# A change to a kernel

A Trainium2 kernel in raw Bass. Each change is traced through the code before it is run; then its result is given, and at the end why.

## The inputs

From the reference program:

~~~python
D_MODEL = 1024
BATCH = 1
SEQ = 512
DEPTH = 1
GDN_HEADS = 4
GDN_HEAD_DIM = 128
GDN_WIDTH = GDN_HEADS * GDN_HEAD_DIM
CONV_WIDTH = 4
CHUNK = 64
SWA_HEADS = 8
SWA_HEAD_DIM = 64
SWA_WIDTH = SWA_HEADS * SWA_HEAD_DIM
DILATED_CONFIGS = ((128, 1), (512, 4), (2048, 16))
BAND_BLOCK = 128
MIX_WIDTH = GDN_WIDTH + SWA_WIDTH
IN_SIZES = (3 * GDN_WIDTH, GDN_WIDTH, GDN_HEADS, GDN_HEADS, SWA_WIDTH, SWA_WIDTH, SWA_WIDTH)
IN_COLS = sum(IN_SIZES)
IN_SPLITS = tuple(int(c) for c in np.cumsum(IN_SIZES)[:-1])
D_FF = 2816
FFN_CONV_WIDTH = 3
RMS_EPS = 1e-6
L2_EPS = 1e-6
SSM_GROUP = 16
SSM_STATE = 64
SSM_WIDTH = D_MODEL // 2
SSM_GROUPS = SSM_WIDTH // SSM_GROUP
HEAD_DIM = 64
N_HEADS = D_MODEL // HEAD_DIM
N_KV = N_HEADS // 4
HPG = N_HEADS // N_KV
ATTN_WIDTH = N_HEADS * HEAD_DIM
KV_WIDTH = N_KV * HEAD_DIM
CMP_BLOCK = 32
CMP_STRIDE = 16
CMP_HIDDEN = 4 * HEAD_DIM
SLC_BLOCK = 64
SLC_TOPK = 16
WINDOW = 512
Q_CHUNK = 64
FORCED_SCORE = 1e4
N_GROUPS = 4
EPS = 1e-6
def setup_inputs(seed=0):
    out = dict(first_inputs(seed))
    for name, value in second_inputs(seed + 1).items():
        if name != "x":
            out[name + "_2"] = value
    return out
def setup_inputs(seed=0):
    import zlib
    import numpy as np
    out = dict(_drawn_inputs(seed))
    spreads = {}
    factors = {'ln1': 2.932,
     'gdn_norm': 5.278,
     'ln2': 3.687,
     'ada_b_2': 3.891,
     'norm1_g_2': 8.0,
     'ssm_lam_re_2': 8.0,
     'ssm_lam_im_2': 5.3,
     'ssm_log_dt_2': 5.835,
     'ssm_b_re_2': 7.019,
     'ssm_b_im_2': 7.405,
     'ssm_c_re_2': 8.0,
     'ssm_c_im_2': 7.351,
     'nsa_cmp_pos_2': 8.0,
     'norm2_g_2': 3.656,
     'moe_b_group_2': 8.0,
     'moe_b_expert_2': 8.0,
     'final_g_2': 2.786}
    for name, (base, spread) in spreads.items():
        noise = np.random.default_rng([zlib.crc32(name.encode()), seed]).standard_normal(out[name].shape)
        drawn = base * np.exp(spread * noise) if base else spread * noise
        out[name] = __import__('jax').numpy.asarray(drawn.astype(out[name].dtype))
    for name, factor in factors.items():
        out[name] = (out[name] * factor).astype(out[name].dtype)
    return out
~~~

## The kernel

This version passes the check below. Parts that the changes do not touch are left out, as marked.

~~~python
import math
from contextlib import ExitStack
from dataclasses import dataclass
import numpy as np
import concourse.bass as bass
from concourse import mybir
F32 = mybir.dt.float32
ALU = mybir.AluOpType
ACT = mybir.ActivationFunctionType
AX = mybir.AxisListType.X
NEG = -1e30
U32 = mybir.dt.uint32
# ... lines 13 to 21 left out
BASE = 40856
HX_END = BASE + 8192
def layout(items):
    at, n = {}, 0
    for name, *shape in items:
        w = int(np.prod(shape))
        at[name] = (n, shape)
# ... lines 29 to 33 left out
COLS_ITEMS = [("ln1", 8), ("ln2", 8), ("n1", 8), ("n2", 8), ("cqkv", 4, 12), ("gdn", 1), ("fconv", 3, 22),
              ("adab", 48), ("c", 8), ("lre", 32), ("lim", 32), ("ldt", 32), ("dskip", 4), ("pos", 2, 16),
              ("alog", 4), ("dtb", 4), ("rb", 36), ("wba", 8, 8), ("wng", 8, 48), ("wr", 8, 36),
# ... lines 37 to 76 left out
    def up(self, name, *key, by=1):
        self.n[name] = self.n.get(name, 0) + by
        self.value[(name, *key)] = self.n[name]
        return self.sem(name), by
    def at(self, name, *key):
        return self.sem(name), 1 if self.counted is None else self.counted[0][(name, *key)]
    def bank_now(self, *key):
        return self.ps[:, self.place[key], :]
    def bank(self, *key):
        return self.ps[:, 0 if self.counted is None else self.counted[1][key], :]
# ... lines 87 to 114 left out
class Memory:
    def __init__(self, nc, ctx):
        self.nc, self.ctx, self.n = nc, ctx, 0
        self.A = ctx.enter_context(nc.sbuf_tensor("arena", [128, BASE], F32))
# ... lines 119 to 131 left out
        self.plain, self.plain_at = self.upper(upper, "plain", [128, ARENA - BASE], F32), BASE
# ... lines 133 to 152 left out
        self.plain, self.plain_at = self.upper(upper, "plain", [128, ARENA - BASE], F32), BASE
# ... lines 154 to 158 left out
    def at(self, o, *shape):
        n = math.prod(shape)
        if o < BASE:
            assert o + n <= BASE, (o, n)
            ap = self.A[:, o:o + n]
        else:
            ap = self.plain[:, o - self.plain_at:o - self.plain_at + n]
        if len(shape) == 2:
            ap = ap.rearrange("p (a b) -> p a b", a=shape[0])
        elif len(shape) == 3:
            ap = ap.rearrange("p (a b c) -> p a b c", a=shape[0], b=shape[1])
        return ap
    def new(self, *shape):
        n = math.prod(shape)
        if self.top < BASE < self.top + n:
            self.top = self.plain_at
        o = self.top
        self.top += n
        assert self.top <= ARENA, self.top
        return self.at(o, *shape)
    def common(self):
# ... lines 180 to 189 left out
        self.C = {n: part(self.col, COLS_AT, n) for n, *_ in COLS_ITEMS}
        self.ident, self.ones = self.K["ident"], self.K["ones"]
        self.K["iota32"], self.K["iota16"] = self.K["iota"][:, 0:32], self.K["iota"][:, 0:16]
        self.rs_tmp = self.new(64)
        small = self.new(8)
        self.ss, self.r4, self.r8 = small[:, 0:4], small[:, 4:8], small
        self.sums = self.rs_tmp[:, 8:24].rearrange("p (h n) -> p h n", h=2)
        self.mod, self.cs, self.sc1, self.sc2 = self.new(48), self.new(8), self.new(8), self.new(8)
        self.pbase = self.top
    def project_views(self):
# ... lines 200 to 208 left out
        self.bb = self.new(128)
# ... lines 210 to 215 left out
    def swa_views(self):
# ... lines 217 to 219 left out
        self.swa_scr = self.top
        self.new(3584 + 12 * 16)
        self.rden = self.new(2, 8)
        self.swa_P = [self.at(self.swa_scr + 512 * i, 512) for i in range(4)] + self.swa_more[0:2]
        self.swa_T = [self.at(self.swa_scr + 2048 + 512 * i, 512) for i in range(3)] + self.swa_more[2:]
        self.swa_st = self.at(self.swa_scr + 3584, 2, 32)
# ... lines 226 to 236 stand in the diff
        self.dl, self.al, self.gm = self.new(8, 4), self.new(4), self.new(4, 2, 4)
        self.gjunk = [self.new(512), self.at(o + 4096, 512)]
        self.lgt = self.bb[:, 0:32]
        self.top = o_c + 6144
        self.KT, self.BT, self.QT, self.DT = (self.new(4, 512) for _ in range(4))
        assert self.at(self.top, 128).offset == self.bb.offset
        self.Ke, self.O = self.at(BASE, 4, 512), self.at(BASE + 2048, 4, 512)
        self.mt, self.Kd = self.O, self.yT[:, 0:4, :]
        self.PT, self.WT = self.BT, self.QT
        self.S, self.vn, self.Sd = [self.X[:, i, :] for i in range(2)], self.X[:, 2, :], self.X[:, 3, :]
    def ffn_views(self):
        self.top = p = self.pbase
# ... lines 249 to 330 left out
    def moe_views(self):
        p, o, new = self.pbase, self.o_att, self.new
# ... lines 333 to 358 left out
        assert self.top <= BASE
        self.top = BASE
# ... lines 361 to 378 left out
    return ap.rearrange("p (h d) -> p h d", h=4)
def fl2(ap):
    return ap.rearrange("p a b -> p (a b)")
H4 = [slice(128 * h, 128 * h + 128) for h in range(4)]
H64 = [slice(0, 64), slice(64, 128)]
# ... lines 384 to 390 stand in the diff
    j = i - lag
    return j // 8 if j >= 7 and j % 8 == 7 else None
@dataclass
class Chunk:
    name: str
# ... lines 396 to 522 left out
def act_program(nc, m, s, p, I):
    a, at, up = nc.scalar, s.at, s.up
    K, C = m.K, m.C
    func = a.activation
    def copy(dst, src, scale=1.0):
        return func(dst, src, ACT.Copy, scale=scale)
    def fence(i):
        a.drain().then_inc(*up("fence_act", i))
        a.wait_ge(*at("fence_pe", i))
        a.wait_ge(*at("fence_dve", i))
        a.wait_ge(*at("fence_pool", i))
# ... lines 534 to 536 left out
    def hi_of(c, k, kind, src):
# ... lines 538 to 540 left out
        copy(m.units[c.part][:, u % 4, 0, :], src).then_inc(*up("gemm_act", "hi", c.part, u))
# ... lines 542 to 558 left out
    def first_gemm(name, n, dst, x, r, hx_hi, ahead=3):
# ... lines 560 to 562 left out
        for t in (2, 3):
            copy(dst[:, t, 0:512], x[:, t, 0:512], r[:, t:t + 1]).then_inc(*up("norm_act", "scaled", n, 0, t))
# ... lines 565 to 570 left out
    def gemm(name, before=None, between=None):
# ... lines 572 to 586 left out
    def narrow(name, n, w, part):
# ... lines 588 to 590 left out
        copy(m.units[part][:, u % 4, 0, 0:8 * n], w.rearrange("p k n -> p (k n)")).then_inc(*up("gemm_act", "nhi", name))
    def item(name, i):
        c = p.chunks[name]
        b = s.bank(c.acc, i)
        if name in GU:
            f = 2 * int(name[2:]) + i % 2
            if i < 2:
# ... lines 598 to 600 left out
                copy(m.fpad[f % 2][:, 2:514], b).then_inc(*up("gemm_act", "fpad", f))
# ... lines 602 to 608 left out
        if name in ("w_in0", "w_in1", "w_in2"):
# ... lines 610 to 612 left out
            copy(m.cpad[f % 2][:, 3:515], b).then_inc(*up("gemm_act", "pad", f))
# ... lines 614 to 619 left out
        elif name == "w_in4":
            copy(m.qbT[:, i, :], b).then_inc(*up("gemm_act", "qb", i))
        elif name == "w_in6":
            copy(m.vb[:, i, :], b).then_inc(*up("gemm_act", "vb", i))
        elif name in ("w2_0", "w2_1"):
            if i % 2 == 0:
                f = 4 * int(name[-1]) + i
                copy(m.qT[:, f, :], b).then_inc(*up("gemm_act", "q2", f))
        elif name == "w2_2":
            dst = (m.kc2, m.vc2)[i // 2]
            for half in range(2):
                copy(dst[0:64, 2 * (i % 2) + half, :], b[H64[half], :]).then_inc(*up("gemm_act", "kvc", i))
        elif name == "w2_4":
            copy(m.vsw[:, i, :], b).then_inc(*up("gemm_act", "vsw", i))
        elif name == "w2_5":
            if i % 2 == 0:
                copy(m.uT[:, i, :], b).then_inc(*up("gemm_act", "u2", i))
# ... lines 637 to 646 left out
    def attention(kind, np_, branches, P, T, st, dst):
        nu = 8 * np_
        for i in range(nu + 14):
            j = i - 3
            if 0 <= j < nu:
# ... lines 652 to 654 left out
                func(P[j % 6][:, 0:n], P[j % 6][:, 0:n], ACT.Exp, bias=st[:, 0, j:j + 1], scale=-1.0,
                     accum_out=st[:, 1, c:c + 1]).then_inc(*up(kind + "_act", "exp", j))
            j = i - 6
            if 0 <= j < nu:
# ... lines 659 to 662 left out
                copy(T[j % 4][:, 0:n], s.bank(kind, "pt", j)[:, 0:n]).then_inc(*up(kind + "_act", "pt", j))
            pr = done_of(i, 13)
            if pr is not None and pr % branches == branches - 1:
                pr //= branches
                a.wait_ge(*at(kind + "_pe", "T", pr))
                copy(dst[:, pr, :], s.bank(kind, "T", pr)).then_inc(*up(kind + "_act", "T", pr))
            yield
    TWOPI, QUARTER = 6.283185, 1.5707963
    def ssm_exp():
        func(m.prm[:, 0, :], C["ldt"], ACT.Exp).then_inc(*up("ssm_act", "dt"))
        a.wait_ge(*at("ssm_dve", "rates"))
        mag = m.mag.rearrange("p l g -> p (l g)")
        func(mag, mag, ACT.Exp).then_inc(*up("ssm_act", "mag"))
    def ssm_sin():
        a.wait_ge(*at("ssm_dve", "lags"))
        for i in range(2):
            ang = m.ang[:, i].rearrange("p l g -> p (l g)")
            func(ang, ang, ACT.Sin, scale=TWOPI, bias=(0.0, QUARTER)[i]).then_inc(*up("ssm_act", "lags"))
    def ssm_turns():
        a.wait_ge(*at("ssm_dve", "rot", 3))
        for i in range(2):
            rot = m.rot[i].rearrange("p g c -> p (g c)")
            func(rot, rot, ACT.Sin, scale=TWOPI, bias=(QUARTER, 0.0)[i]).then_inc(*up("ssm_act", "rot"))
    def ssm():
# ... lines 687 to 690 left out
        for f in range(4):
            for step in range(28):
                yield
                if step in (1, 3):
# ... lines 695 to 698 left out
                    copy(m.Ut[0:64, :, 4 * h:4 * h + 4, :],
                         s.bank("ssm", "u", f, h)[0:64, :].rearrange("p (j g i) -> p g j i", j=4, g=8)
                         ).then_inc(*up("ssm_act", "u", f, h))
                if step == 5:
                    a.wait_ge(*at("ssm_pe", "uG", f))
                    copy(m.uG.rearrange("p g n -> p (g n)"), s.bank("ssm", "uG", f)).then_inc(*up("ssm_act", "uG", f))
                if step in (7, 9):
                    h = step // 2 - 3
                    a.wait_ge(*at("ssm_pe", "min", f, h))
                    copy(m.minT[:, 4 * h:4 * h + 4, :].rearrange("p g n -> p (g n)"),
                         s.bank("ssm", "min", f, h)).then_inc(*up("ssm_act", "min", f, h))
                if step == 11:
                    a.wait_ge(*at("ssm_pe", "v", f))
                    copy(m.vS, s.bank("ssm", "v", f)).then_inc(*up("ssm_act", "v", f))
                if step in (15, 17):
# ... lines 714 to 717 left out
                    copy(m.G[0:16, 4 * h:4 * h + 4, :].rearrange("p g n -> p (g n)"),
                         s.bank("ssm", "G", f, h)[0:16, :]).then_inc(*up("ssm_act", "G", f, h))
                if step in (23, 25):
                    h = step // 2 - 11
                    a.wait_ge(*at("ssm_pe", "y", f, h))
                    copy(m.Yt[0:64, :, 4 * h:4 * h + 4, :].rearrange("p j g o -> p g j o"),
                         s.bank("ssm", "y", f, h)[0:64, :].rearrange("p (g j o) -> p g j o", g=4, j=8)
                         ).then_inc(*up("ssm_act", "y", f, h))
    def row_of(key, half):
        a.wait_ge(*at("row_pe", key, half))
        copy(m.grow[:, 512 * half:512 * half + 512], s.bank("row", key, half)).then_inc(*up("row_act", key, half))
    def router_T(h, t):
        a.wait_ge(*at("rx_pe", "xt", h, t))
        copy(m.x4T[h][t], s.bank("rx", h, t)).then_inc(*up("rx_act", "xt", h, t))
# ... lines 732 to 736 left out
    func(m.rs_tmp[:, 63:64], m.cpad[0][:, 0:1], ACT.Sqrt)
# ... lines 738 to 740 left out
    root("ln1", m.r4, m.rs_tmp[:, 0:4])
    a.wait_ge(*at("dma_ln"))
    def hx_hi(f):
        a.wait_ge(*at("norm_pe", "xt", "ln1", f))
        copy(m.hx["in"][:, 0, f, :], s.bank("hx", "ln1", f), C["ln1"][:, f:f + 1]).then_inc(*up("norm_act", "hi", "ln1", f))
# ... lines 746 to 752 left out
    narrow("wba", 8, C["wba"], "in")
    for i in range(4):
        item("w_in6", i)
    fence(0)
    g = m.g
    G3 = lambda i: g[:, i, :].rearrange("p (t h) -> p t h", t=4)
# ... lines 759 to 772 stand in the diff
                func(g[:, 5, :], g[:, 5, :], ACT.Exp).then_inc(*up("gdn_act", "egl"))
                func(g[:, 3, :], g[:, 2, :], ACT.Exp).then_inc(*up("gdn_act", "eg"))
            t, n = GDN_TURN.get(i - 1, (0, 0))
            if n == 2:
                a.wait_ge(*at("gdn_pe", "qkv", t, 2))
                a.wait_ge(*at("gdn_dve", "beta"))
# ... lines 779 to 804 stand in the diff
            if lv:
                a.wait_ge(*at("gdn_pe", "dX", lv - 1, t))
            copy(m.Y[:, t, :], s.bank("gdn", "Y", lv, t)).then_inc(*up("gdn_act", "Y", lv, t))
    for t in range(4):
        a.wait_ge(*at("gdn_pe", "U", t))
        copy(m.U[:, t, :], s.bank("gdn", "U", t)).then_inc(*up("gdn_act", "U", t))
    for c in range(8):
        t, rows = c // 2, H64[c % 2]
        a.wait_ge(*at("gdn_pe", "o", c))
        copy(m.O[rows, t, :], s.bank("gdn", "o", c)[rows, :]).then_inc(*up("gdn_act", "O", c))
        if c % 2:
            a.wait_ge(*at("gdn_act", "O", c))
            for h in range(4):
                func(m.Y[:, t, H4[h]], m.O[:, t, H4[h]], ACT.Square,
                     accum_out=g[:, 1, 4 * t + h:4 * t + h + 1]).then_inc(*up("gdn_act", "osq", t, h))
    root("go", g[:, 1, :], m.rs_tmp[:, 0:16])
    for f in (0, 2):
        a.wait_ge(*at("gdn_pe", "yT", f))
        copy(m.yT[:, f, :], s.bank("gdn", "yT", f), C["gdn"][:, 0:1]).then_inc(*up("gdn_act", "yT", f))
    fence(9)
# ... lines 825 to 836 left out
    root("ln2", m.r4, m.rs_tmp[:, 0:4])
    def hx_hi(f):
        a.wait_ge(*at("norm_pe", "xt", "ln2", f))
        copy(m.hx["mid"][:, 0, f, :], s.bank("hx", "ln2", f), C["ln2"][:, f:f + 1]).then_inc(*up("norm_act", "hi", "ln2", f))
    first_gemm("gu0", "ln2", m.xs1, m.x, m.r4, hx_hi)
    func(m.cs, C["c"], ACT.Silu).then_inc(*up("ada_act"))
# ... lines 843 to 845 left out
    for c, name in enumerate(DOWN):
        def between(k):
            if c == 4:
                t, j = divmod(k, 2)
# ... lines 850 to 855 left out
    func(m.rs_tmp[:, 63:64], ones1, ACT.Sqrt)
# ... lines 857 to 864 left out
    root("n1", m.r8, m.rs_tmp[:, 0:8])
    def hx_hi(f):
        a.wait_ge(*at("norm_dve", "copied", "n1", f))
        copy(m.hx["mid"][:, 0, f, :], m.hx_tmp1[f % 4]).then_inc(*up("norm_act", "hi", "n1", f))
    first_gemm("w2_0", "n1", m.x, m.xl, m.r8, hx_hi)
    for c, name in enumerate(W2):
        def between(k):
            if c == 1 and k in (0, 1, 6, 7):
                t = k % 4 if k < 2 else k - 4
                xt = m.xl[:, t, :]
                copy(xt, xt, m.r4[:, t:t + 1]).then_inc(*up("norm_act", "xb", t))
# ... lines 876 to 882 left out
    narrow("wng", 48, C["wng"], "mid")
# ... lines 884 to 888 left out
    fence(13)
# ... lines 890 to 898 left out
    def cmp_exp(t):
        Sf = m.cp[t % 2].rearrange("p a b -> p (a b)")
        a.wait_ge(*at("cmp_dve", "s", t, 1))
        func(Sf, Sf, ACT.Exp, scale=0.125).then_inc(*up("cmp_act", "exp", t))
    def cmp_pt(t):
# ... lines 904 to 906 left out
        copy(m.cpt[t % 2], s.bank("cmp", "pt", t)).then_inc(*up("cmp_act", "pt", t))
# ... lines 908 to 912 left out
    fence(15)
    run(attention("nsa", 16, 2, m.nsa_P, m.nsa_T, m.nsa_st, m.attT), ssm())
    fence(16)
# ... lines 916 to 927 left out
    func(m.rs_tmp[:, 63:64], ones1, ACT.Sqrt)
# ... lines 929 to 941 left out
    root("n2", m.r4, m.rs_tmp[:, 0:4])
    func(m.rs_tmp[:, 63:64], ones1, ACT.Exp)
    a.wait_ge(*at("route", "gsub"))
    func(m.ge, m.ge, ACT.Exp).then_inc(*up("route_act", "gexp"))
    for t in range(4):
        copy(m.xs5[:, t, :], m.x4[:, t, :], m.r4[:, t:t + 1]).then_inc(*up("norm_act", "scaled", "n2", t))
# ... lines 948 to 950 left out
    func(m.rt[:, 4, :], m.rt[:, 4, :], ACT.Exp).then_inc(*up("route_act", "eexp"))
    a.wait_ge(*at("dma_xs"))
    def tokens(key, xT, i):
# ... lines 954 to 958 left out
        for f in range(4, 8):
            ins = func(xT[:, f, :], s.bank("moe", key, i, 1)[:, H4[f - 4]], ACT.Identity,
                       bias=m.mod[:, 24 + f:25 + f], scale=m.sc2[:, f:f + 1])
        ins.then_inc(*up("moe_act", key, i))
    def more_hidden(d):
# ... lines 964 to 966 left out
        copy(fl2(m.aTd), s.bank("moe", "aTd", d)[:, 0:256]).then_inc(*up("moe_act", "aTd", d))
# ... lines 968 to 987 left out
    func(m.rs_tmp[:, 63:64], ones1, ACT.Sqrt)
# ... lines 989 to 1001 left out
    root("fg", m.r4, m.rs_tmp[:, 0:4])
    a.wait_ge(*at("norm_dve", "rstd", "fg"))
    a.wait_ge(*at("fin_dve", "fg"))
    copy(m.x4[:, 0, :], m.x4[:, 0, :], m.r4[:, 0:1]).then_inc(*up("fin_act", "out", 0))
def dve_program(nc, m, s, p):
    v, at, up = nc.vector, s.at, s.up
    K, C, ident, ones = m.K, m.C, m.ident, m.ones
# ... lines 1009 to 1011 left out
    def fence(i):
        v.drain().then_inc(*up("fence_dve", i))
        v.wait_ge(*at("fence_pe", i))
        v.wait_ge(*at("fence_act", i))
        v.wait_ge(*at("fence_pool", i))
    def rstd(n, r, ss, width):
        k = r.shape[-1]
        mean, q = m.rs_tmp[:, 0:k], m.rs_tmp[:, 32:32 + k]
# ... lines 1020 to 1022 left out
        ch = Chain(v, s, "norm_dve")
# ... lines 1024 to 1029 left out
    def first_lo(name, n, part, scale, ahead):
        H = m.hx[part]
        for f in range(8):
            v.wait_ge(*at("norm_act", "hi", n, f))
            stt(H[:, 1, f, :], s.bank("hx", n, f), scale[:, f:f + 1], H[:, 0, f, :].bitcast(F32), MUL,
# ... lines 1035 to 1045 left out
    def lo_of(c, k, kind, src):
        u = p.unit[c.name, k, kind]
        v.wait_ge(*at("gemm_act", "hi", c.part, u))
        U = m.units[c.part]
        tt(U[:, u % 4, 1, :], src, U[:, u % 4, 0, :].bitcast(F32), SUB).then_inc(*up("gemm_dve", "lo", c.part, u))
    def gemm(name, before=None, between=None):
# ... lines 1052 to 1062 left out
    def narrow(name, n, w, part, tmp):
        u = p.unit[name] % 4
        U = m.units[part]
        v.wait_ge(*at("gemm_act", "nhi", name))
        tt(U[:, u, 1, 0:8 * n], w.rearrange("p k n -> p (k n)"), U[:, u, 0, 0:8 * n].bitcast(F32),
# ... lines 1068 to 1070 left out
    def item(name, i):
# ... lines 1072 to 1074 left out
        if name in GU:
            f = 2 * int(name[2:]) + i % 2
            acc, pad = m.facc[f % 2], m.fpad[f % 2]
            if i < 2:
                v.wait_ge(*at("gemm_act", "fpad", f))
                for j in range(3):
                    wj = C["fconv"][:, j, f:f + 1]
# ... lines 1082 to 1090 left out
        elif name in ("w_in0", "w_in1", "w_in2"):
# ... lines 1092 to 1096 left out
            for j in range(4):
                wj = C["cqkv"][:, j, f:f + 1]
# ... lines 1099 to 1170 left out
        ch = Chain(v, s, "swa_dve")
# ... lines 1172 to 1177 left out
    def nsa_finish(n, o, den):
        pr, br = divmod(n, 2)
        h0 = 8 * (pr // 4) + pr % 4
        ch = Chain(v, s, "nsa_dve")
# ... lines 1182 to 1189 left out
    def ssm_lags():
        ch = Chain(v, s, "ssm_dve")
# ... lines 1192 to 1195 left out
        ch(tt(q(1), C["lre"], q(0), MUL))
        ch(tt(m.mag, lag, bc(q(1).unsqueeze(1), 9, 32), MUL), "rates")
        ch(tt(q(2), C["lim"], q(0), MUL))
# ... lines 1199 to 1207 left out
        ch = Chain(v, s, "ssm_dve")
# ... lines 1209 to 1214 left out
    def ssm_tables():
        ch = Chain(v, s, "ssm_dve")
        q = lambda i: m.prm[:, i, :]
        are, aim, den, cr, ci, a1, a2 = [q(i) for i in range(5, 12)]
        lre, lim, sn, cs = C["lre"], C["lim"], m.ang[:, 0], m.ang[:, 1]
# ... lines 1220 to 1254 left out
    def ssm():
        ch = Chain(v, s, "ssm_dve")
# ... lines 1257 to 1262 left out
        for f in range(4):
# ... lines 1264 to 1269 left out
            for step in range(28):
# ... lines 1271 to 1311 left out
                if step == 27:
                    v.wait_ge(*at("ssm_pe", "out", f))
                    u = m.uT[:, f, :].rearrange("p (c j) -> p c j", j=8)
                    stt(u, u, C["dskip"][:, f:f + 1], s.bank("ssm", "out", f).rearrange("p (j c) -> p c j", j=8), MUL,
# ... lines 1316 to 1331 left out
    first_lo("w_in0", "ln1", "in", C["ln1"], 0)
# ... lines 1333 to 1342 left out
    narrow("wba", 8, C["wba"], "in", m.ba_tmp)
    v.wait_ge(*at("gemm_pe", "rows", "wba"))
    v.tensor_copy(m.bb[:, 0:32], s.bank("rows", "wba")[:, 0:32]).then_inc(*up("gemm_dve", "rows", "wba"))
    fence(0)
    g = m.g
    G3 = lambda i: g[:, i, :].rearrange("p (t h) -> p t h", t=4)
    def gdn_front():
        ch = Chain(v, s, "gdn_dve")
        lb = m.lgt.rearrange("p (t c) -> p t c", t=4)
        w1, w2 = G3(10), G3(11)
        v.wait_ge(*at("gemm_dve", "rows", "wba"))
# ... lines 1354 to 1362 stand in the diff
                for c in range(2):
                    ins = ts(m.gm[:, :, c, :], G3(1), K["blk"][:, 64 * c:64 * c + 1], None, MUL)
# ... lines 1365 to 1371 stand in the diff
                ch(v.tensor_copy(g[:, 4, :], b[:, 16:32]), "gcopy")
                ch(tt(g[:, 5, :], g[:, 4, :], g[:, 2, :], SUB))
                ch(ts(g[:, 5, :], g[:, 5, :], 0.0, None, ALU.min), "gdiff")
                ts(g[:, 12, :], g[:, 2, :], -1.0, None, MUL).then_inc(*up("gdn_dve", "ngc"))
            t, n = GDN_TURN.get(i - 1, (0, 2))
            if n < 2:
                b = s.bank("gdn", "qkv", t, n)
                v.wait_ge(*at("gdn_pe", "qkv", t, n))
                rows = (m.qt, m.kt)[n][:, t, :]
# ... lines 1381 to 1391 stand in the diff
                ch(tt(g[:, 10, :], g[:, 7, :], g[:, 5, :], MUL))
                ch(tt(g[:, 11, :], g[:, 6, :], g[:, 3, :], MUL), "facs")
                for t in range(2):
                    yield
                    factors(t)
    def factors(t):
        for n, (src, fi) in enumerate(((m.kt, 7), (m.kt, 8), (m.qt, 6))):
            if t >= 2:
                v.wait_ge(*at("gdn_pe", "op", t - 2, n))
            tt(m.gtmp[(4 * t + n) % 8], hv(src[:, t, :]), fac(fi, t), MUL).then_inc(*up("gdn_dve", "op", t, n))
    fac = lambda i, t: bc(g[:, i, 4 * t:4 * t + 4].unsqueeze(2), 4, 128)
# ... lines 1403 to 1415 stand in the diff
        tt(m.AT[:, t, :], s.bank("gdn", "kk", t), m.X[:, t, :], MUL).then_inc(*up("gdn_dve", "AT", t))
        v.wait_ge(*at("gdn_pe", "kq", t))
        tt(m.PT[:, t, :], s.bank("gdn", "kq", t), m.X[:, t, :], MUL).then_inc(*up("gdn_dve", "PT", t))
# ... lines 1419 to 1426 stand in the diff
                v.wait_ge(*at("gdn_pe", "dX", lv, t))
                tt(m.X[:, t, :], m.X[:, t, :], s.bank("gdn", "dX", lv, t), SUB).then_inc(*up("gdn_dve", "Xn", lv, t))
            v.wait_ge(*at("gdn_pe", "dXT", lv, t))
            tt(m.XT[:, t, :], m.XT[:, t, :], s.bank("gdn", "dXT", lv, t), SUB).then_inc(*up("gdn_dve", "XT", lv, t))
    v.wait_ge(*at("gdn_pe", "Y", 4, 3))
    v.memset(m.S[0], 0.0).then_inc(*up("gdn_dve", "S", 0))
    for t in range(4):
        v.wait_ge(*at("gdn_pe", "W", t))
        ts(m.WT[:, t, :], s.bank("gdn", "W", t), -1.0, None, MUL).then_inc(*up("gdn_dve", "W", t))
    for c in range(8):
        t, rows = c // 2, H64[c % 2]
        S = m.S[c % 2]
        v.wait_ge(*at("gdn_pe", "ws", c))
        v.wait_ge(*at("gdn_act", "U", t))
        tt(m.vn[rows, :], s.bank("gdn", "ws", c)[rows, :], m.U[rows, t, :], ADD).then_inc(*up("gdn_dve", "vn", c))
        if c < 7:
            tt(hv(m.Sd), hv(S), bc(m.dl[:, c, :].unsqueeze(2), 4, 128), MUL).then_inc(*up("gdn_dve", "Sd", c))
            v.wait_ge(*at("gdn_pe", "dS", c))
            v.wait_ge(*at("gdn_dve", "Sd", c))
            tt(m.S[1 - c % 2], m.Sd, s.bank("gdn", "dS", c), ADD).then_inc(*up("gdn_dve", "S", c + 1))
    v.wait_ge(*at("gdn_act", "osq", 3, 3))
    rstd("go", g[:, 1, :], g[:, 1, :], 128.0)
    for t in range(4):
        v.wait_ge(*at("gdn_pool", "oz", t))
        tt(hv(m.O[:, t, :]), hv(m.O[:, t, :]), fac(1, t), MUL).then_inc(*up("gdn_dve", "on", t))
    for f in (1, 3):
        v.wait_ge(*at("gdn_pe", "yT", f))
        ts(m.yT[:, f, :], s.bank("gdn", "yT", f), C["gdn"][:, 0:1], None, MUL).then_inc(*up("gdn_dve", "yT", f))
    fence(9)
# ... lines 1456 to 1461 left out
    ch = Chain(v, s, "norm_dve")
# ... lines 1463 to 1466 left out
    first_lo("gu0", "ln2", "mid", C["ln2"], 2)
# ... lines 1468 to 1485 left out
    def ada_add(c):
        v.wait_ge(*at("ada_pe", c))
        tt(m.mod[:, 4 * c:4 * c + 4], s.bank("ada", c)[:, 0:4], C["adab"][:, 4 * c:4 * c + 4],
# ... lines 1489 to 1502 left out
    for c, name in enumerate(DOWN):
        def between(k):
# ... lines 1505 to 1510 left out
            if c == 5 and k == 4:
                v.wait_ge(*at("gemm_dve", "mod", 11))
                stt(m.sc1, m.mod[:, 8:16], 1.0, C["n1"], ADD, MUL)
                stt(m.sc2, m.mod[:, 32:40], 1.0, C["n2"], ADD, MUL).then_inc(*up("norm_dve", "sc"))
# ... lines 1515 to 1523 left out
    ch = Chain(v, s, "norm_dve")
    mean, q = m.rs_tmp[:, 0:8], m.rs_tmp[:, 32:40]
# ... lines 1526 to 1548 left out
    def windows(kv, parts):
        src = (m.kc2, m.vc2)[kv]
        for i in parts:
            view = bass.AP(src.tensor, src.offset + 8 * i, [list(src.ap[0]), [2, 4], [512, 4], [16, 31]])
            tt(m.win[kv][:, 4 * i:4 * i + 4, :].rearrange("p l (g n) -> p l g n", g=4), view,
               bc(C["pos"][:, kv, 4 * i:4 * i + 4].unsqueeze(2).unsqueeze(3), 4, 4, 31), ADD).then_inc(*up("cmp_dve", "win", kv, i))
# ... lines 1555 to 1562 left out
    narrow("wng", 48, C["wng"], "mid", m.ng_tmp)
    for i in range(4):
        item("w2_5", i)
    fence(13)
# ... lines 1567 to 1579 left out
    ch = Chain(v, s, "cmp_dve")
# ... lines 1581 to 1616 left out
    fence(15)
    run(attention("nsa", 16, lambda i: K["cb"], m.nsa_P, m.nsa_st, nsa_finish), ssm())
    fence(16)
    for half in range(2):
        row_of("g1", m.mod[:, 16:24], m.diag1, half)
    tt(m.wr_b, C["wr"], bc(m.mod[:, 24:32].unsqueeze(2), 8, 36), MUL).then_inc(*up("row_dve", "wr_b"))
    tt(C["wr"], C["wr"], bc(m.sc2.unsqueeze(2), 8, 36), MUL).then_inc(*up("rx_dve", "wr"))
    for c, name in enumerate(MERGE):
        gemm(name, MERGE[c - 1] if c else None)
        if c == 0:
            v.wait_ge(*at("row_pe", "wr_c"))
            tt(m.wr_c, s.bank("wr_c")[:, 0:36], C["rb"], ADD).then_inc(*up("row_dve", "wr_c"))
# ... lines 1629 to 1649 left out
    ch = Chain(v, s, "norm_dve")
# ... lines 1651 to 1698 left out
    ch = Chain(v, s, "fin_dve")
# ... lines 1700 to 1713 left out
    at, up, K = s.at, s.up, m.K
# ... lines 1715 to 1717 left out
    ch = Chain(v, s, "route")
# ... lines 1719 to 1801 left out
def pool_program(nc, m, s, p, I):
    g, at, up = nc.gpsimd, s.at, s.up
    K = m.K
    tt, ts = g.tensor_tensor, g.tensor_scalar
    SUB, ADD, MUL = ALU.subtract, ALU.add, ALU.mult
    def fence(i):
        g.drain().then_inc(*up("fence_pool", i))
        g.wait_ge(*at("fence_pe", i))
        g.wait_ge(*at("fence_act", i))
        g.wait_ge(*at("fence_dve", i))
    fill = Chain(g, s, "fill_pool")
    def gemm(name):
        c = p.chunks[name]
        U = m.units[c.part]
        for k in range(1, c.kn, 2):
            u = p.unit[name, k, "w"]
            g.wait_ge(*at("gemm_act", "hi", c.part, u))
            tt(U[:, u % 4, 1, :], c.w[:, k, :], U[:, u % 4, 0, :].bitcast(F32),
               SUB).then_inc(*up("gemm_pool", "lo", c.part, u))
    def attention():
        for n in range(16):
            pr = n // 2
            dst = m.att[:, :, H128(pr)].rearrange("p t (a d) -> p t a d", a=2)
            g.wait_ge(*at("nsa_dve", "out", n))
            if n % 2:
                g.wait_ge(*at("nsa_pool", "fin", n - 1))
            fin = m.fin[n % 2].rearrange("p (a t d) -> p a t d", a=2, t=4)
            for a in range(2):
# ... lines 1830 to 1842 stand in the diff
                g.wait_ge(*at("gdn_pe", "Y", lv - 1, t))
            else:
                g.wait_ge(*at("gdn_dve", "AT", t))
            tt(hv(m.mt[:, t, :]), hv(m.AT[:, t, :]), bc(K["mb"][:, lv, :].unsqueeze(1), 4, 128),
               MUL).then_inc(*up("gdn_pool", "mt", lv, t))
        for t in range(4):
            if lv == 0:
                tt(hv(m.Ke[:, t, :]), hv(m.kt[:, t, :]), fac(9, t), MUL).then_inc(*up("gdn_pool", "Ke", t))
            if lv == 1:
                tt(hv(m.Kd[:, t, :]), hv(m.kt[:, t, :]), fac(10, t), MUL).then_inc(*up("gdn_pool", "Kd", t))
    for t in range(4):
        g.wait_ge(*at("gdn_act", "osq", t, 3))
        tt(m.O[:, t, :], m.O[:, t, :], m.z[:, t, :], MUL).then_inc(*up("gdn_pool", "oz", t))
    fence(9)
    for name in GU:
        gemm(name)
    fence(13)
    fence(15)
# ... lines 1861 to 1863 left out
    fence(16)
# ... lines 1865 to 1930 left out
def pe_program(nc, m, s, p):
    pe, at, up = nc.tensor, s.at, s.up
    K, C, ident, ones = m.K, m.C, m.ident, m.ones
# ... lines 1934 to 1942 left out
    def fence(i):
        pe.drain().then_inc(*up("fence_pe", i))
        pe.wait_ge(*at("fence_act", i))
        pe.wait_ge(*at("fence_dve", i))
        pe.wait_ge(*at("fence_pool", i))
# ... lines 1948 to 1966 left out
    def gemm(name, hx=None, ahead=None):
        c = p.chunks[name]
        U = m.units[c.part]
# ... lines 1970 to 1973 left out
        for k in range(c.kn):
# ... lines 1975 to 1977 left out
            wh, wl = U[:, wu % 4, 0, :], U[:, wu % 4, 1, :]
            pe.wait_ge(*at("gemm_pool" if c.lo[k % 2] == "G" else "gemm_dve", "lo", c.part, wu))
            if c.act is None:
                wait_hx(hx[0], k)
                ah, al = m.hx[hx[1]][:, 0, k, :], m.hx[hx[1]][:, 1, k, :]
            else:
                au = p.unit[name, k, "a"]
                pe.wait_ge(*at("gemm_dve", "lo", c.part, au))
                ah, al = U[:, au % 4, 0, :], U[:, au % 4, 1, :]
            sh, sl, mh, ml = (ah, al, wh, wl) if c.tokens else (wh, wl, ah, al)
# ... lines 1988 to 1996 left out
    def narrow(name, n, tmp, hx):
        U, u = m.units[p_part[name]], p.unit[name] % 4
        H = m.hx[hx[1]]
        hi, lo = U[:, u, 0, 0:8 * n], U[:, u, 1, 0:8 * n]
# ... lines 2001 to 2051 left out
    def ssm():
        def bank(key, *until):
            return take(("ssm", *key), until, among=(7,))
        for _ in range(LEAD):
            yield
        for f in range(4):
            uj = m.uT[:, f, :].rearrange("p (c j) -> p j c", j=8)
            for step in range(28):
# ... lines 2060 to 2107 left out
                                        m.CA[:, n, 1:9, :].rearrange("p l i -> p (l i)"), start=False, stop=True)
                    ins.then_inc(*up("ssm_pe", "y", f, h))
                if step == 26:
                    b = bank(("out", f), "ssm_dve", "out", f)
                    pe.wait_ge(*at("ssm_act", "y", f, 1))
                    for j in range(8):
# ... lines 2114 to 2122 stand in the diff
                pe.matmul(b[:, 16:32], K["blk"], m.g[:, 1, :], start=True, stop=True)
                pe.matmul(b[:, 32:64], ones, m.gm.rearrange("p t c h -> p (t c h)"), start=True,
                          stop=True).then_inc(*up("gdn_pe", "g"))
            if i in GDN_TURN:
                t, n = GDN_TURN[i]
                b = take(("gdn", "qkv", t, n), ("gdn_act" if n == 2 else "gdn_dve", "qkv", t, n), among=(7,))
                for h in range(4):
                    ins = tp(b[:, H4[h]], m.cT[:, 4 * n + h, H4[t]])
                ins.then_inc(*up("gdn_pe", "qkv", t, n))
    def first_X(t):
        b = take(("gdn", "X", t), ("gdn_act", "X", t))
        pe.wait_ge(*at("gdn_dve", "XT0", t))
        for q in H4:
            ins = tp(b[:, q], m.XT[:, t, q])
        ins.then_inc(*up("gdn_pe", "X", t))
# ... lines 2138 to 2146 left out
                  [values(m.vsw, 4 * br + 2 * (h // 4) + i) for i in range(2)]) for h in range(8) for br in range(2)]
    pe.wait_ge(*at("dma_id"))
    first_gemm("w_in0", "ln1", m.x0, False, "in")
    for name in WIN[1:]:
        gemm(name, ("ln1", "in"))
    narrow("wba", 8, m.ba_tmp, ("ln1", "in"))
# ... lines 2153 to 2171 stand in the diff
            ins = pe.matmul(b[:, q], m.KT[:, t, q], m.BT[:, t, q], start=True, stop=True)
        ins.then_inc(*up("gdn_pe", "kk", t))
        b = take(("gdn", "kq", t), ("gdn_dve", "PT", t))
# ... lines 2175 to 2180 stand in the diff
    for lv in range(5):
        for t in range(4):
            b = take(("gdn", "Y", lv, t), ("gdn_act", "Y", lv, t))
            pe.wait_ge(*at("gdn_pool", "mt", lv, t))
            if lv:
                pe.wait_ge(*at("gdn_dve", "XT", lv - 1, t))
            else:
                pe.wait_ge(*at("gdn_act", "X", t))
            for q in H4:
                ins = pe.matmul(b[:, q], m.mt[:, t, q], m.X[:, t, q], start=True, stop=True)
            ins.then_inc(*up("gdn_pe", "Y", lv, t))
        for t in range(4):
            b = take(("gdn", "dXT", lv, t), ("gdn_dve", "XT", lv, t))
            pe.wait_ge(*at("gdn_act", "Y", lv, t))
            for q in H4:
                ins = pe.matmul(b[:, q], m.Y[:, t, q], m.XT[:, t, q], start=True, stop=True)
            ins.then_inc(*up("gdn_pe", "dXT", lv, t))
            if lv < 4:
                b = take(("gdn", "dX", lv, t), ("gdn_dve", "Xn", lv, t))
                for q in H4:
                    ins = pe.matmul(b[:, q], m.XT[:, t, q], m.Y[:, t, q], start=True, stop=True)
                ins.then_inc(*up("gdn_pe", "dX", lv, t))
    pe.wait_ge(*at("gdn_pool", "Kd", 3))
    for t in range(4):
        b = take(("gdn", "U", t), ("gdn_act", "U", t))
        pe.wait_ge(*at("gdn_dve", "XT", 4, t))
        for q in H4:
            ins = pe.matmul(b[:, q], m.XT[:, t, q], m.Vb[:, t, q], start=True, stop=True)
        ins.then_inc(*up("gdn_pe", "U", t))
        b = take(("gdn", "W", t), ("gdn_dve", "W", t))
        for q in H4:
            ins = pe.matmul(b[:, q], m.Ke[:, t, q], m.XT[:, t, q], start=True, stop=True)
        ins.then_inc(*up("gdn_pe", "W", t))
    for c in range(8):
# ... lines 2215 to 2217 left out
        S = m.S[c % 2]
        b = take(("gdn", "ws", c), ("gdn_dve", "vn", c))
# ... lines 2220 to 2223 left out
        ins.then_inc(*up("gdn_pe", "ws", c))
        b = take(("gdn", "o", c), ("gdn_act", "O", c))
# ... lines 2226 to 2228 left out
        if c < 7:
            b2 = take(("gdn", "dS", c), ("gdn_dve", "S", c + 1))
            for q in H4:
                ins = pe.matmul(b2[:, q], m.Kd[rows, t, q], m.vn[rows, q], start=True, stop=True)
            ins.then_inc(*up("gdn_pe", "dS", c))
        for h, q in enumerate(H4):
            ins = pe.matmul(b[rows, q], m.PT[rows, t, sc[h]], m.vn[rows, q], start=False, stop=h == 3)
        ins.then_inc(*up("gdn_pe", "o", c))
    for f in range(4):
        b = take(("gdn", "yT", f), (("gdn_act", "gdn_dve")[f % 2], "yT", f))
# ... lines 2239 to 2242 left out
        ins.then_inc(*up("gdn_pe", "yT", f))
    fence(9)
# ... lines 2245 to 2268 left out
    fence(13)
# ... lines 2270 to 2280 left out
    for kv in range(2):
        b = take(("cmp", "o", kv), ("cmp_dve", "o", kv))
        pe.wait_ge(*at("cmp_act", "hid", kv, 1))
        for gi in range(4):
            hid = [m.hid[kv][:, hh, 32 * gi:32 * gi + 31] for hh in range(2)]
            if kv == 0:
                o, c0 = 64 * (gi % 2), 32 * (gi // 2)
                ins = group(b[o:o + 64, c0:c0 + 31], [(C["cw2"][:, 0, hh, :], hid[hh]) for hh in range(2)])
            else:
                ins = group(b[0:31, 64 * gi:64 * gi + 64], [(hid[hh], C["cw2"][:, 1, hh, :]) for hh in range(2)])
# ... lines 2291 to 2326 left out
    fence(15)
    run(attention("nsa", nsa_pairs, 2, m.nsa_P, m.nsa_T, m.att, (0, 1, 2), (3, 4), (5, 6)), ssm())
    fence(16)
# ... lines 2330 to 2343 left out
    def router(h, t, engine):
# ... lines 2345 to 2348 left out
        for f in range(4):
            ins = pe.matmul(b[:, 36 * t:36 * t + 36], m.x4T[h][t][:, H4[f]], C["wr"][:, 4 * h + f, :],
# ... lines 2351 to 2458 left out
def sp_program(nc, m, s, p, I, out):
    sp, at, up = nc.sync, s.at, s.up
    before = {}
    def fence(i):
        sp.wait_ge(*at("fence_pe", i))
        sp.wait_ge(*at("fence_act", i))
        sp.wait_ge(*at("fence_dve", i))
        sp.wait_ge(*at("fence_pool", i))
# ... lines 2467 to 2482 left out
        before[slot] = name
# ... lines 2484 to 2500 left out
    for name in p.ring:
        if name == "gu0":
            sp.wait_ge(*at("gdn_pool", "oz", 3))
        if name == "glu":
            for f in range(4):
                place_T(f)
            fence(16)
# ... lines 2508 to 2527 left out
def lay_out(w):
    f = lambda n: np.asarray(w[n], np.float32)
    def chunks(m, kt=None):
# ... lines 2531 to 2608 left out
        I = {n[3:]: nc.dram_tensor(n, a.shape, F32, kind="ExternalInput").ap() for n, a in arrays.items()}
# ... lines 2610 to 2615 left out
~~~

## The check

Each version is built for the chip and then run in the instruction-level simulator with its race detector on. The run must end, and the outputs must be finite and agree with the reference within bounds. A version can fail by a data race, a semaphore race, a deadlock, NaN or inf, wrong values, a read of memory that it has not written, or a refusal by the build. The simulator fills memory that was never written with NaN and refuses most reads of bytes that still belong to an earlier tile. The race detector takes semaphore waits and drains, with what follows from them, as order. Queue order serves between TensorE's matmuls and transposes, except in the row-tile case below; on another engine it does not order a compute instruction's write after an earlier compute instruction's read, whatever the distance. It also counts as data races, when nothing orders them, two engines on one PSUM bank and 32-partition quadrant, reads included; two matmuls from different row tiles of one tiling mode into one bank and quadrant; and two Pool instructions in which different Q7 cores both read or both write the same 16 partitions, the cores being counted from each operand's start partition. A wait on an engine's compute instruction covers its earlier compute instructions. Most reads of SBUF or PSUM bytes last written under another tensor's name are refused, padding included.

## Change 1, to the kernel above

~~~diff
--- before.py
+++ after.py
@@ -226,11 +226,11 @@
         self.swa_end = self.top
     def gdn_views(self):
         o_c = self.pbase + 4096
-        self.AT, self.XT, self.X = self.at(o_c, 4, 512), self.at(o_c + 2048, 4, 512), self.at(o_c + 4096, 4, 512)
+        self.AT, self.XT, self.X = self.at(0, 4, 512), self.at(2048, 4, 512), self.at(o_c + 4096, 4, 512)
         self.gtmp = [self.at(o_c + 512 * i, 4, 128) for i in range(8)]
         o = self.swa_end
         self.qt, self.kt = self.at(o, 4, 512), self.at(o + 2048, 4, 512)
-        self.Y, self.U = self.qt, self.kt
+        self.Y = self.U = self.at(BASE + 4096, 4, 512)
         self.Vb = self.at(3 * SLOT + 2048, 4, 512)
         self.top = self.mark1
         self.g = self.new(13, 16)
@@ -384,7 +384,8 @@
 def H128(i):
     return slice(128 * i, 128 * i + 128)
 LEAD = 12
-GDN_TURN = {8 + 3 * i: divmod(i, 3) for i in range(12)}
+GDN_TURN = {4: (0, 0), 6: (0, 1), 8: (1, 0), 10: (1, 1), 15: (0, 2), 17: (2, 0), 19: (2, 1), 21: (1, 2),
+            23: (3, 0), 25: (3, 1), 27: (2, 2), 29: (3, 2)}
 def tile_of(i):
     return i // 2 % 4
 def done_of(i, lag):
@@ -759,14 +760,15 @@
     def gdn_front():
         ch = Chain(a, s, "gdn_act")
         lb = m.lgt.rearrange("p (t c) -> p t c", t=4)
-        a.wait_ge(*at("gdn_dve", "absx"))
-        func(G3(0), lb[:, :, 0:4], ACT.Exp, scale=-1.0).then_inc(*up("gdn_act", "expb"))
-        ch(func(G3(11), G3(11), ACT.Exp, scale=-1.0))
-        func(m.al, C["alog"], ACT.Exp).then_inc(*up("gdn_act", "alog"))
-        func(G3(11), G3(11), ACT.Ln, bias=1.0).then_inc(*up("gdn_act", "softplus"))
-        for i in range(43):
+        for i in range(37):
             yield
             if i == 6:
+                a.wait_ge(*at("gdn_dve", "absx"))
+                func(G3(0), lb[:, :, 0:4], ACT.Exp, scale=-1.0).then_inc(*up("gdn_act", "expb"))
+                ch(func(G3(11), G3(11), ACT.Exp, scale=-1.0))
+                func(m.al, C["alog"], ACT.Exp).then_inc(*up("gdn_act", "alog"))
+                func(G3(11), G3(11), ACT.Ln, bias=1.0).then_inc(*up("gdn_act", "softplus"))
+            if i == 14:
                 a.wait_ge(*at("gdn_dve", "gdiff"))
                 func(m.dl.rearrange("p a h -> p (a h)"), s.bank("gdn", "g")[:, 32:64],
                      ACT.Exp).then_inc(*up("gdn_act", "dl"))
@@ -779,26 +781,31 @@
                 for h in range(4):
                     copy(m.Vb[:, t, H4[h]], s.bank("gdn", "qkv", t, 2)[:, H4[h]],
                          g[:, 0, 4 * t + h:4 * t + h + 1]).then_inc(*up("gdn_act", "qkv", t, 2))
-            if i == 41:
+            if i == 36:
                 root("gqk", m.g[:, 6:8, :].rearrange("p a b -> p (a b)"), m.rs_tmp[:, 0:32])
+                func(m.rs_tmp[:, 63:64], m.al[:, 0:1], ACT.Exp)
     run(attention("swa", 4, 1, m.swa_P, m.swa_T, m.swa_st, m.yT[:, 4:8, :]), gdn_front())
     fence(1)
-    for t in range(4):
+    def op_copies(t):
         for n, dst in enumerate((m.KT, m.BT, m.QT, m.DT)):
             a.wait_ge(*at("gdn_pe", "op", t, n))
             copy(dst[:, t, :], s.bank("gdn", "op", t, n)).then_inc(*up("gdn_act", "op", t, n))
-    def first_X(t):
-        a.wait_ge(*at("gdn_pe", "X", t))
-        copy(m.X[:, t, :], s.bank("gdn", "X", t)).then_inc(*up("gdn_act", "X", t))
-    for t in range(4):
+    def decays(t):
         pv = hv(s.bank("gdn", "decay", t))
         a.wait_ge(*at("gdn_pe", "decay", t))
         for h in range(4):
             ins = func(m.X[:, t, H4[h]], pv[:, h, :], ACT.Exp, bias=g[:, 12, 4 * t + h:4 * t + h + 1])
             ins.then_inc(*up("gdn_act", "E", t))
-        if t:
-            first_X(t - 1)
-    first_X(3)
+    def first_X(t):
+        a.wait_ge(*at("gdn_pe", "X", t))
+        copy(m.X[:, t, :], s.bank("gdn", "X", t)).then_inc(*up("gdn_act", "X", t))
+    for t in range(4):
+        op_copies(t)
+        if t == 3:
+            first_X(0)
+        decays(t)
+    for t in range(1, 4):
+        first_X(t)
     for lv in range(5):
         for t in range(4):
             a.wait_ge(*at("gdn_pe", "Y", lv, t))
@@ -1354,9 +1361,9 @@
         ch(tt(w1, lb[:, :, 4:8], bc(C["dtb"].unsqueeze(1), 4, 4), ADD))
         ch(stt(w2, w1, -1.0, w1, MUL, ALU.max), "absx")
         ch(ts(w1, w1, 0.0, None, ALU.max))
-        for i in range(43):
+        for i in range(38):
             yield
-            if i == 2:
+            if i == 8:
                 v.wait_ge(*at("gdn_act", "softplus"))
                 ch(tt(w1, w1, w2, ADD))
                 ch(stt(G3(1), w1, -1.0, bc(m.al.unsqueeze(1), 4, 4), MUL, MUL))
@@ -1365,7 +1372,7 @@
                     ins.then_inc(*up("gdn_dve", "gm"))
                 ch(ts(G3(0), G3(0), 1.0, None, ADD))
                 ch(v.reciprocal(G3(0), G3(0)), "beta")
-            if i == 5:
+            if i == 13:
                 b = s.bank("gdn", "g")
                 v.wait_ge(*at("gdn_pe", "g"))
                 v.tensor_copy(g[:, 2, :], b[:, 0:16]).then_inc(*up("gdn_dve", "gcum"))
@@ -1381,11 +1388,11 @@
                 ch(v.tensor_copy(rows, b), "qkv", t, n)
                 ch(tt(m.gjunk[n], rows, rows, MUL))
                 v.reduce_sum(g[:, 6 + n, 4 * t:4 * t + 4], hv(m.gjunk[n]), AX).then_inc(*up("gdn_dve", "sums", t, n))
-            if i == 41:
+            if i == 36:
                 v.wait_ge(*at("gdn_dve", "sums", 3, 1))
                 qk = g[:, 6:8, :].rearrange("p a b -> p (a b)")
                 rstd("gqk", qk, qk, 1.0)
-            if i == 42:
+            if i == 37:
                 ch(ts(g[:, 6, :], g[:, 6, :], 128.0 ** -0.5, None, MUL))
                 ch(tt(g[:, 8, :], g[:, 7, :], g[:, 0, :], MUL))
                 ch(tt(g[:, 9, :], g[:, 8, :], g[:, 3, :], MUL))
@@ -1403,13 +1410,13 @@
     run(attention("swa", 4, lambda i: table_of(2 * (i // 8) + i % 2), m.swa_P, m.swa_st, swa_finish), gdn_front())
     fence(1)
     ch = Chain(v, s, "gdn_dve")
-    factors(2)
-    factors(3)
     def rows_R(t):
-        v.wait_ge(*at("gdn_pool", "op", t, 3))
         tt(hv(m.Y[:, t, :]), bc(K["triU"].unsqueeze(1), 4, 128), fac(1, t), MUL).then_inc(*up("gdn_dve", "R", t))
     rows_R(0)
     rows_R(1)
+    factors(2)
+    rows_R(2)
+    rows_R(3)
     for t in range(4):
         v.wait_ge(*at("gdn_pe", "kk", t))
         v.wait_ge(*at("gdn_act", "E", t))
@@ -1419,8 +1426,8 @@
         v.wait_ge(*at("gdn_dve", "AT", t))
         ch(tt(hv(m.XT[:, t, :]), hv(m.AT[:, t, :]), bc(K["m1"].unsqueeze(1), 4, 128), MUL))
         ch(tt(hv(m.XT[:, t, :]), bc(ident.unsqueeze(1), 4, 128), hv(m.XT[:, t, :]), SUB), "XT0", t)
-        if t < 2:
-            rows_R(t + 2)
+        if t == 0:
+            factors(3)
     for lv in range(5):
         for t in range(4):
             if lv < 4:
@@ -1830,13 +1837,17 @@
                 ins = tt(dst[:, :, a, :], dst[:, :, a, :], fin[:, a], ADD)
             ins.then_inc(*up("nsa_pool", "fin", n))
     fence(0)
-    fence(1)
     fac = lambda i, t: bc(m.g[:, i, 4 * t:4 * t + 4].unsqueeze(2), 4, 128)
-    g.wait_ge(*at("gdn_dve", "facs"))
-    for t in range(4):
+    def factors(t):
         if t >= 2:
             g.wait_ge(*at("gdn_pe", "op", t - 2, 3))
         tt(m.gtmp[(4 * t + 3) % 8], hv(m.qt[:, t, :]), fac(11, t), MUL).then_inc(*up("gdn_pool", "op", t, 3))
+    g.wait_ge(*at("gdn_dve", "facs"))
+    factors(0)
+    factors(1)
+    fence(1)
+    factors(2)
+    factors(3)
     for lv in range(5):
         for t in range(4):
             if lv:
@@ -2114,9 +2125,9 @@
                         ins = tp(b[:, 64 * j:64 * j + 64], m.Yt[0:64, j].rearrange("p g i -> p (g i)"), 64)
                     ins.then_inc(*up("ssm_pe", "out", f))
     def gdn_front():
-        for i in range(42):
+        for i in range(30):
             yield
-            if i == 4:
+            if i == 12:
                 b = take(("gdn", "g"), ("gdn_dve", "gcopy"), ("gdn_act", "dl"), among=(7,))
                 pe.wait_ge(*at("gdn_dve", "gm"))
                 pe.matmul(b[:, 0:16], K["triU"], m.g[:, 1, :], start=True, stop=True)
@@ -2153,19 +2164,20 @@
     fence(0)
     run(attention("swa", swa_pairs, 1, m.swa_P, m.swa_T, m.yb, (0, 1, 2), (3, 4), (5, 6)), gdn_front())
     fence(1)
-    for t in range(4):
+    def gdn_op(t):
         for n in range(4):
             b = take(("gdn", "op", t, n), ("gdn_act", "op", t, n))
             pe.wait_ge(*at("gdn_pool" if n == 3 else "gdn_dve", "op", t, n))
             for h in range(4):
                 ins = tp(b[:, H4[h]], m.gtmp[(4 * t + n) % 8][:, h, :])
             ins.then_inc(*up("gdn_pe", "op", t, n))
-    for t in range(4):
+    def gdn_decay(t):
         b = take(("gdn", "decay", t), ("gdn_act", "E", t))
         pe.wait_ge(*at("gdn_dve", "R", t))
         pe.matmul(b, ones, m.Y[:, t, :], start=True, stop=False)
         pe.matmul(hv(b), ident, bc(K["tneg"].unsqueeze(1), 4, 128), start=False,
                   stop=True).then_inc(*up("gdn_pe", "decay", t))
+    def gdn_kk(t):
         b = take(("gdn", "kk", t), ("gdn_dve", "AT", t))
         pe.wait_ge(*at("gdn_act", "op", t, 3))
         for q in H4:
@@ -2175,6 +2187,15 @@
         for q in H4:
             ins = pe.matmul(b[:, q], m.KT[:, t, q], m.QT[:, t, q], start=True, stop=True)
         ins.then_inc(*up("gdn_pe", "kq", t))
+    gdn_op(0)
+    gdn_decay(0)
+    gdn_op(1)
+    for t in range(4):
+        if t < 3:
+            gdn_decay(t + 1)
+        gdn_kk(t)
+        if t < 2:
+            gdn_op(t + 2)
         if t:
             first_X(t - 1)
     first_X(3)
~~~

### Trace

1. The diff in order.
- `gdn_views`: AT and XT move to `at(0..)` and `at(2048..)`. Y and U become one buffer at BASE+4096.
- `GDN_TURN`: new turns 4, 6, 8, 10, 15 ... 29, all on bank 7.
- ACT `gdn_front`: the exps move to i=6 and the decay exps to i=14. `root("gqk")` is at i=36, followed by a new `func(m.rs_tmp[:, 63:64], m.al[:, 0:1], ACT.Exp)`.
- ACT after fence 1: op copies, decays and first_X are interleaved.
- DVE front: steps 8, 13, 36 and 37. DVE after the fence: the rows_R and factors order changes, and the wait on pool "op" is dropped.
- Pool: factors 0 and 1 move before fence(1).
- PE: the g matmuls go to i=12, and the op/decay/kk order changes.

2. AT and XT: does a DMA land at 0..4095 during the GDN? The printed ring line makes `gu0` wait for `gdn_pool oz 3`. oz follows O, which follows U and W, the last readers of XT, and AT's last reader is the level-4 `mt`. Slot assignments and any chunk between w_in and gu0 are left out. The printed lines show no clash.

3. Y and U in one buffer: can U overwrite a live Y? ACT writes `m.U[:, t, :]` after `gdn_pe U t`. PE issued U after every `dXT` of level 4, and the Trainium skill's tensor engine page says matmuls complete in program order, so all reads of Y are done. The Square then writes `m.Y[:, t, ...]` at odd c, which is now U[t]. U[t] is read by DVE in vn 2t and 2t+1. The `o` matmuls read vn, and the Square follows `gdn_pe o c`. For c=1: vn 1, o 1, O copy, Square. For c=7 the same holds. Closed, given that the left-out wait before `o` is on vn, which it must be to read vn. Y at BASE+4096..6143 lies above Ke (BASE..+2047) and O (BASE+2048..+4095), so it is disjoint from both.

4. The dropped wait `gdn_pool op t 3` in rows_R: it guarded qt, which Y used to alias. Y is no longer qt, and gtmp no longer lies under AT/XT. The first write to Y comes after fence(1). Closed.

5. Pool factors(0) and (1) before fence(1) write gtmp[3] and gtmp[7], at o_c+1536 and o_c+3584. Do they hit data still being read? If cT lies at o_c (its placement is left out), those are chunks 3 and 7, q and k. The last q/k transpose is turn 25, (3,1). DVE reaches "facs" only after `sums 3 1`, which followed `gdn_pe qkv 3 1`. The later turns 27 and 29 are n=2 and read chunks 8..11, beyond gtmp. Pool waits on facs, which also covers qt and g[:, 11]. Closed.

6. Bank 7 and front order: PE takes (0,0) at 4, (0,1) at 6, (1,0) at 8, (1,1) at 10, g at 12, then (0,2) at 15. DVE copies at 5, 7, 9 and 11. DVE at 8 waits for softplus, issued by ACT at 6, which needs absx from before DVE's loop. PE at 12 waits for gm from DVE at 8, DVE at 13 waits for g, and ACT at 14 waits for gdiff. The next take releases on gcopy and dl. The last turn, 29, is consumed by ACT at 30, inside its range of 37. No cycle.

7. After the fence, PE runs: op0, decay0, op1, decay1, kk0, op2, decay2, kk1, op3, X0, decay3, kk2, X1, kk3, X2, X3. ACT runs: op0, decay0, op1, decay1, op2, decay2, op3, X0, decay3, X1, X2, X3. The two orders agree. DVE runs R0, R1, factors2 (needs op0), R2, R3, then t=0 (kk0, E0, kq0), then factors3 (needs op1), all earlier on PE. Pool factors 2 and 3 need op 0 and 1 likewise. X[t] is overwritten by first_X only after PE's X t, which follows XT0 and hence DVE's AT and PT reads. No deadlock.

8. The new ACT instruction after `root("gqk", ...)`. Its input `m.al` was written by ACT at i=6. ACT later waited on gdiff, which followed softplus, so that write is complete. Its output is rs_tmp column 63. Who else uses column 63 then? In `rstd`: `k = r.shape[-1]` and `mean, q = m.rs_tmp[:, 0:k], m.rs_tmp[:, 32:32 + k]`. For "gqk", r is `g[:, 6:8, :]` flattened, 2 × 16 = 32, and the root call confirms it with `m.rs_tmp[:, 0:32]`. So q is columns 32..63, and column 63 is its last.

9. Does an order close it? The new func has no increment and follows the root, so DVE's wait on the root does not cover it. ACT waits for nothing between root and the func, so it cannot be ordered after DVE's later use either. DVE's q lines (1020 to 1029) are left out. ACT's root takes only mean as source, and q, a scratch as wide as r, fits a correction of the root made after it returns. On that use DVE writes and reads column 63 while ACT writes it. If q were used only before the root, the pair would be ordered.

10. Are the other column-63 warm-ups of the same kind? After `root("n2", m.r4, ...)` k is 4, so q is 32..35. For n1, q is 32:40. For "go", k=16 and q is 32..47. Only gqk reaches 63, so those passing sites give no cover here.

11. Weighing: the aliasing of Y/U, the early pool factors and the new PE order close. The unordered ACT write to rs_tmp column 63 beside DVE's q in the gqk rstd stays open and depends on no particular schedule. The detector is expected to report a data race in SBUF, before any value effect. The remaining doubt is the hidden body of rstd.

Verdict before the run: it fails with a data race (chance of passing: 12 in 100).

### Result

The version failed with a data race.

~~~text
RaceCondition: Single-core race (core 0)
WRITE(arena) without proper synchronization with prior op WRITE(arena) which is Activation instruction #203, but this WRITE is only synchronized with Activation instructions through #202.
Prior Instruction I-813 : ACT Activation out=[dt.float32@arena_set+21296:[[40856, 128], [1, 1]]] in=[dt.float32@arena_set+40177:[[40856, 128], [1, 1]], 0, 1, 0] func=ActivationFunctionType.Exp 
Current Instruction I-3713 : DVE TensorTensor wait:S[norm_dve]>=25 out=[dt.float32@arena_set+21265:[[40856, 128], [1, 32]]] in=[dt.float32@arena_set+40033:[[40856, 128], [1, 32]], dt.float32@arena_set+40033:[[40856, 128], [1, 32]]] op=AluOpType.mult  update:S[norm_dve]++1
~~~

## Trying a fix

Steps 8 and 9 found it. I-813, ACT #203, is the new Exp, writing 21296, column 63 of `rs_tmp`. I-3713 is DVE squaring the 32 values at 40033 into q, 21265 to 21296. Its wait reaches only #202. The Exp needs an output nobody uses: `m.al`, already consumed.

~~~diff
--- before.py
+++ after.py
@@ -784,5 +784,5 @@
             if i == 36:
                 root("gqk", m.g[:, 6:8, :].rearrange("p a b -> p (a b)"), m.rs_tmp[:, 0:32])
-                func(m.rs_tmp[:, 63:64], m.al[:, 0:1], ACT.Exp)
+                func(m.al[:, 0:1], m.al[:, 0:1], ACT.Exp)
     run(attention("swa", 4, 1, m.swa_P, m.swa_T, m.swa_st, m.yT[:, 4:8, :]), gdn_front())
     fence(1)
~~~

The Exp no longer touches q. Its new target `m.al` has one printed DVE reader, at i=8, and ACT's wait on `gdiff` at i=14 orders the overwrite after that read and after the first write of `al`. No semaphore count, wait or space total changes. The remaining risk is a fault the first one hid, chiefly at the moved `AT`, `XT` and `Y`, whose neighbours are left out; that keeps the odds below certainty. Chance of passing: 80 in 100.

The patched version passed the check.

One sentence above needs correcting: the wait printed on I-3713 counts `norm_dve`, DVE's own semaphore, and DVE's order after ACT #202 comes from an earlier wait, in the left-out body of `rstd`. The run confirms that moving the output off q's last column removes the race; the patched version was not run on a chip. This cures the fault: both shared bytes and race are gone, with no order added. It gives up column 0 of `m.al`, which now holds an exponential of its old value. "An output nobody uses" rests on left-out lines too: printed code shows no later reader. The widths in step 10 call for no other mend.

## Why change 1 failed

The rule is that a wait covers an engine's instructions only up to the one whose increment it counts. DVE waits for the root, and the dummy Exp comes after it. Before the change nothing on ACT followed `root("gqk", ...)` in this branch, so that wait covered ACT's last touch of `rs_tmp` there.

A chip could be harmed. The Trainium skill's architecture page calls unsynchronised access to the same memory a real hazard. Its ScalarE page puts a switch to another table set at about 2.66 µs, so the Exp may land late, over q's column for tile 3, head 3 of the k sums. How q is used after the write that the message shows is left out.

The trace in hindsight. The forecast before the run was right. Step 8 decided it by setting column 63 against k = 32, and step 9 by showing that DVE's wait on the root does not cover the instruction after it. Step 9 inferred from left-out lines that q is used after the root; the message confirms at least a DVE write there. Step 2 rested on left-out ring and slot lines, step 3 on a left-out wait before the `o` matmuls, and step 5 on the placement of cT. The patched version keeps the Y/U alias, the moved AT and XT, the early Pool factors and the new PE order, so its pass settles those doubts for the simulator.

To carry over. When a dummy activation is added after an instruction whose increment another engine waits for, check its output column against everything that engine touches, at the widest call, before some other wait or fence orders it after the dummy: the earlier increment does not cover the dummy.
